# A change to a kernel

A Trainium2 kernel in raw Bass. Each change is traced through the code before it is run; then its result is given, and at the end why.

## The inputs

From the reference program:

~~~python
D_MODEL = 1024
BATCH = 1
SEQ = 512
DEPTH = 1
ATT_HEADS = 8
ATT_HEAD_DIM = 64
IDX_HEADS = 8
IDX_HEAD_DIM = 64
TOPK_MAX = 256
Q_BLOCK = 128
RET_HEADS = 4
RET_HEAD_DIM = 128
RET_CHUNK = 128
ROPE_THETA = 10000.0
ATT_WIDTH = ATT_HEADS * ATT_HEAD_DIM
RET_WIDTH = RET_HEADS * RET_HEAD_DIM
MIX_WIDTH = ATT_WIDTH + RET_WIDTH
IN_SPLITS = (ATT_WIDTH, ATT_WIDTH, ATT_WIDTH, IDX_HEADS * IDX_HEAD_DIM, IDX_HEAD_DIM, IDX_HEADS,
             RET_WIDTH, RET_WIDTH, RET_WIDTH, RET_WIDTH)
IN_WIDTH = sum(IN_SPLITS)
N_GROUPS = 4
EXPERTS_PER_GROUP = 8
N_EXPERTS = N_GROUPS * EXPERTS_PER_GROUP
EXPERT_TOPK = 2
D_EXPERT = 256
N_MOD = 6
EPS = 1e-6
kernel_name = 'hybrid_dsa_retention_hmoe_block'
_drawn_inputs = setup_inputs
def setup_inputs(seed: int = 0) -> dict:
    key = jax.random.key(seed)
    ks = jax.random.split(key, 20)
    f32 = jnp.float32
    nrm = lambda k, shape, s: jax.random.normal(k, shape, f32) * s
    L = DEPTH
    x = jax.random.normal(ks[0], (BATCH, SEQ, D_MODEL), f32)
    c = jax.random.normal(ks[1], (BATCH, D_MODEL), f32)
    positions = (jax.random.randint(ks[2], (BATCH, 1), 0, 1024) + jnp.arange(SEQ)[None, :]).astype(jnp.int32)
    return {
        'x': x,
        'c': c,
        'positions': positions,
        'g_pre_mix': 1.0 + nrm(ks[3], (L, D_MODEL), 0.05),
        'w_ada': nrm(ks[4], (L, D_MODEL, N_MOD * D_MODEL), 0.5 * D_MODEL ** -0.5),
        'b_ada': nrm(ks[5], (L, N_MOD * D_MODEL), 0.02),
        'w_in': nrm(ks[6], (L, D_MODEL, IN_WIDTH), D_MODEL ** -0.5),
        'w_out': nrm(ks[7], (L, MIX_WIDTH, D_MODEL), MIX_WIDTH ** -0.5),
        'g_post_mix': 1.0 + nrm(ks[8], (L, D_MODEL), 0.05),
        'g_pre_ffn': 1.0 + nrm(ks[9], (L, D_MODEL), 0.05),
        'w_group': nrm(ks[10], (L, D_MODEL, N_GROUPS), D_MODEL ** -0.5),
        'b_group': nrm(ks[11], (L, N_GROUPS), 0.01),
        'w_expert': nrm(ks[12], (L, D_MODEL, N_EXPERTS), D_MODEL ** -0.5),
        'b_expert': nrm(ks[13], (L, N_EXPERTS), 0.01),
        'w_gate_exp': nrm(ks[14], (L, N_EXPERTS, D_MODEL, D_EXPERT), D_MODEL ** -0.5),
        'w_up_exp': nrm(ks[15], (L, N_EXPERTS, D_MODEL, D_EXPERT), D_MODEL ** -0.5),
        'w_down_exp': nrm(ks[16], (L, N_EXPERTS, D_EXPERT, D_MODEL), D_EXPERT ** -0.5),
        'g_post_ffn': 1.0 + nrm(ks[17], (L, D_MODEL), 0.05),
    }
def setup_inputs(seed=0):
    import zlib
    import numpy as np
    out = dict(_drawn_inputs(seed))
    spreads = {}
    factors = {'b_group': 3.057, 'b_expert': 2.802, 'g_post_ffn': 3.832}
    for name, (base, spread) in spreads.items():
        noise = np.random.default_rng([zlib.crc32(name.encode()), seed]).standard_normal(out[name].shape)
        drawn = base * np.exp(spread * noise) if base else spread * noise
        out[name] = __import__('jax').numpy.asarray(drawn.astype(out[name].dtype))
    for name, factor in factors.items():
        out[name] = (out[name] * factor).astype(out[name].dtype)
    return out
~~~

## The kernel

This version passes the check below. Parts that the changes do not touch are left out, as marked.

~~~python
from contextlib import ExitStack
import math
import numpy as np
import concourse.bass as bass
from concourse import mybir
P = 128
D = 1024
S = 512
NB = S // P
KD = D // P
HEADS, DH = 8, 64
RHEADS, RDH = 4, 128
# ... lines 13 to 22 left out
MAGIC = 1.5 * 2.0 ** 23
TWO_PI = (6.28125, 0.0019350051879882812, 3.019916050268e-07)
HALF = P // 2
# ... lines 26 to 47 left out
GU_LANDED = {p: sum(64 if q in SOON else 32 for q in ORDER[:POS[p] + 1] if GU_SLOT[q] == GU_SLOT[p]) for p in ORDER}
# ... lines 49 to 52 left out
NOBODY = 8 * S
# ... lines 54 to 64 left out
I32 = mybir.dt.int32
U32 = mybir.dt.uint32
COL = {"qa": 0, "ka": 512, "va": 1024, "qi": 1536, "kw": 2048, "qr": 2120, "kr": 2632, "vr": 3144, "gr": 3656}
KW = DH + HEADS
KINDS = ["qi", "kw", "ka", "qa", "va", "qr", "kr", "vr", "gr"]
TURNED = ("qi", "kw", "ka", "qa", "qr", "kr")
def last_block(kind):
    return 0 if kind == "kw" else NB - 1
PROJECTED = [(kind, b) for kind in KINDS for b in range(last_block(kind) + 1)]
ITEMS = ([("ada", 0), ("ada", 1), ("ada", 2), ("ada", 3), ("in", "qi"), ("in", "kw"), ("ada", 4), ("in", "ka"),
          ("ada", 5), ("in", "qa"), ("ada", 6), ("in", "va"), ("ada", 7), ("in", "qr"), ("ada", 8), ("in", "kr"),
# ... lines 76 to 78 left out
ADA_BESIDE = {kind: 4 + i for i, kind in enumerate(k for k in KINDS if k != "kw")}
C_ID, C_CAUSAL, C_LT, C_ONES, C_TRIG, C_IOTA = 0, 128, 256, 384, 512, 516
# ... lines 81 to 85 left out
C_ZERO = C_EPS + 1
NCONST = C_ZERO + 1
def shape_constants():
    c = np.zeros((P, NCONST), np.float32)
    i = np.arange(P)
    c[:, C_ID:C_ID + P] = np.eye(P)
    c[:, C_CAUSAL:C_CAUSAL + P] = np.where(i[None, :] <= i[:, None], 0.0, NEG)
    c[:, C_LT:C_LT + P] = i[:, None] < i[None, :]
# ... lines 94 to 100 stand in the diff
    part, far, a, s = i // HALF, i // 32 % 2, i // 4 % 8, i % 4
    c[:, C_ROW:C_ROW + P] = 2 * (32 * far + 8 * s + a) + part + 1
    c[:, C_EPS] = EPS
    g = 1.0 - 2.0 ** (-5.0 - np.arange(RHEADS))
    diff = np.arange(S)[None, None, :] - i[:, None, None]
    decay = np.where(diff >= 0, np.exp(np.log(g)[None, :, None] * np.maximum(diff, 0)), 0.0) * RDH ** -0.5
    pair = (np.arange(NB)[None, :, None] * P + i[:, None, None]) * 2 + np.arange(2)[None, None, :]
    c[:, C_PAIR:C_PAIR + 2 * NB] = pair.reshape(P, 2 * NB) - NOBODY
    e = np.arange(NE)
    c[:, C_KEY:C_KEY + NE] = NE - 1 - e + np.where(e < FIXED, 2.0 * NE * S * (FIXED - e), 0.0)
    return c, decay.reshape(P, RHEADS * S).astype(np.float32)
IHEADS = [(b, h) for b in range(1, NB) for h in range(HEADS)]
AHEADS = [(b, h) for b in range(NB) for h in range(HEADS)]
class Plan:
    def __init__(self):
        self.bank, self.before, last = {}, {}, {}
        self.tp, self.sc, self.rope, self.unit, self.scores = {}, {}, {}, {}, 0
        self.v = {}
        def use(name, bank, width=1):
            self.bank[name] = bank
            self.before[name] = [last[b] for b in range(bank, bank + width) if b in last]
            for b in range(bank, bank + width):
# ... lines 123 to 139 left out
        idx_from, att_from, ret_from = units.index(("ka", 0)), units.index(("va", 0)), units.index(("gr", 0))
        for n, (s, b) in enumerate(units):
            name = ("unit", s, b)
            if (s, b) == ("ka", 0):
                use(("kwback",), 7)
            self.unit[name] = n
            use(name, n % 2)
            step(*name)
            if s in TURNED:
                self.rope[name] = len(self.rope)
# ... lines 150 to 178 left out
            if s in ("ka", "va", "kr") and b == NB - 1:
                m = {"ka": 2, "va": 3, "kr": 4}[s]
# ... lines 181 to 199 left out
        use(("table",), 7)
# ... lines 201 to 208 left out
def build(nc, t, out):
    plan = Plan()
    steps = plan.steps
    with ExitStack() as ctx:
        def sb(name, words, dt=F32, parts=P):
            return ctx.enter_context(nc.sbuf_tensor(name, [parts, words], dt))
        def sem(name):
            return ctx.enter_context(nc.semaphore(name))
        psum = ctx.enter_context(nc.psum_tensor("psum", [P, 8 * 512], F32))
        ps = [psum[:, i * 512:(i + 1) * 512] for i in range(8)]
        ring = sb("ring", RING * SLOT)
        xs = sb("xs", NB * D)
        hT = sb("hT", KD * S)
        work = sb("work", 4 * 2048 + 512)
        both_bufs = sb("both_bufs", 2048 + 2560)
        ropebuf, retbuf = both_bufs[:, 0:2048], both_bufs[:, 2048:4608]
        rows = sb("rows", 4 * D)
        accB, G1, S2, T2 = (rows[:, i * D:(i + 1) * D] for i in range(4))
        score = sb("score", P * (2 + 3 + 4))
        cst = sb("cst", NCONST)
# ... lines 229 to 234 left out
        ctl = sb("ctl", NOV + 1 + NE, I32)
        gix = sb("gix", 1, U32)
        six = sb("six", 1, U32)
        x3 = xs[:, :].rearrange("p (b d) -> p b d", b=NB)
        hT3 = hT[:, :].rearrange("p (k t) -> p k t", k=KD)
        ident = cst[:, C_ID:C_ID + P]
        ones = cst[:, C_ONES:C_ONES + P]
        qaT = work[:, 0:2048].rearrange("p (c t) -> p c t", c=4)
        kaT = work[:, 2048:4096].rearrange("p (c t) -> p c t", c=4)
        va = work[:, 4096:6144].rearrange("p (b e) -> p b e", b=NB)
        qiT = work[:, 6144:8192].rearrange("p (c t) -> p c t", c=4)
# ... lines 246 to 256 stand in the diff
        mixA = work[:, 6144:8192].rearrange("p (c t) -> p c t", c=4)
        Rsb = work[:, 0:2048].rearrange("p (b e) -> p b e", b=NB)
        def tail(s):
# ... lines 260 to 264 left out
        into.update(qr=qrT, kr=krT)
# ... lines 266 to 268 left out
        def gate_and_up(s):
            if s < RING:
                return ring[:, s * SLOT:s * SLOT + 2 * KD * F]
            return (rows[:, :], both_bufs[:, 0:2 * KD * F], xs[:, 0:2 * KD * F])[s - RING]
# ... lines 273 to 277 left out
        def cols(at, n):
            return sm[:, at:at + n]
# ... lines 280 to 304 left out
        x_ss, x_r, x_n = sem("x_ss"), sem("x_r"), sem("x_n")
        wout_done = sem("wout_done")
# ... lines 307 to 314 stand in the diff
        relu_ready, relu_used = sem("relu_ready"), sem("relu_used")
        mod_done, mod_ready = sem("mod_done"), sem("mod_ready")
        it_ready, kw_out = sem("it_ready"), sem("kw_out")
# ... lines 318 to 359 left out
        h2_dram = nc.dram_tensor("h2_rows", [S, D], F32, kind="Internal").ap()
        st_dram = nc.dram_tensor("norm_rows", [2, D], F32, kind="Internal").ap()
        y_dram = nc.dram_tensor("pair_rows", [2 * S, D], F32, kind="Internal").ap()
# ... lines 363 to 376 left out
        def bank(use):
            return ps[plan.bank[use]]
        def read_out(use):
# ... lines 380 to 384 left out
            if use == ("kwback",):
                return rope_ab, plan.rope[("unit", "ka", 0)] + 1
            if use in plan.rope:
                return rope_ab, plan.rope[use] + 1
            if use in plan.v:
                return v_ready, plan.v[use] + 1
            if kind == "unit":
# ... lines 392 to 400 left out
                    "rank": lambda: (early_ready, 1),
                    "wout": lambda: (mix_n, use[1] + 1)}[kind]()
# ... lines 403 to 408 stand in the diff
            if kind == "ada":
                return ada_done, what + 1
            if kind == "in":
                return unit_done, plan.unit[("unit", what, last_block(what))] + 1
            return wout_done, NB
        def rotated(kind):
            return roped, plan.rope[("unit", kind, last_block(kind))] + 1
# ... lines 416 to 423 stand in the diff
            return evac, plan.tp[use] + 1 - KD
        XG = [work[:, (4 + i) * D:(5 + i) * D] for i in range(GATHERS)]
        XT = [hT[:, (2 + i) * KD * P:(3 + i) * KD * P].rearrange("p (k c) -> p k c", k=KD) for i in range(2)]
# ... lines 427 to 431 left out
        YG = [room[:, i * 2 * D:(i + 1) * 2 * D].rearrange("p (j d) -> p j d", j=2)
              for room in (rows, both_bufs) for i in range(2)]
        BLANK = score[:, 0:D]
        SEL = [score[:, i * S:(i + 1) * S] for i in range(DIRECT)]
        SUM_BANK, SUMMED = (2, 4, 0, 6), 2
# ... lines 437 to 443 left out
        def load_half(sp, e, s, part, signal):
            w = KD * F // 2
            at = gate_and_up(s)
            for m, weights in enumerate((wg_d, wu_d)):
                sp.dma_start(at[:, (2 * m + part) * w:(2 * m + part + 1) * w],
                             pick(weights, e)[:, part * w:(part + 1) * w]).then_inc(signal, 16)
        def load_down(sp, e, s, signal):
            sp.dma_start(down_rows(s), pick(wd_d, e)).then_inc(signal, 16)
        def load_down_half(sp, e, s, part, signal):
            c = slice(part * D, (part + 1) * D)
# ... lines 454 to 459 left out
        def iT(h, j):
            at = (0, 512, 896, 1152)[j] + (h % 2) * 1280
            return retbuf[:, at:at + S - j * P]
        zero = cst[:, C_ZERO:C_ZERO + 1]
        eps = cst[:, C_EPS:C_EPS + 1]
# ... lines 465 to 472 left out
        SMX = [xs[:, i * 512:(i + 1) * 512] for i in range(2)]
        PEX = [xs[:, 1024 + i * 512:1536 + i * 512] for i in range(2)]
# ... lines 475 to 485 left out
        def rt(at, n):
            return score[:, at:at + NB * n].rearrange("p (b n) -> p b n", b=NB)
        def spare(at, n):
            return retbuf[:, 2048 + at:2048 + at + n]
        LG, GMAX, GSUBV, GEXV, GSUM, GTOP = rt(0, 36), rt(144, 1), rt(152, NG), rt(168, NG), rt(184, 1), rt(188, 1)
# ... lines 491 to 512 left out
        RANK_AT, EARLY_AT = (spare(at, NB * NEARLY).rearrange("p (b n) -> p b n", b=NB) for at in (320, 336))
# ... lines 514 to 518 left out
        def _(sp):
            sp.dma_start(cst[:, :], t["cst"]).then_inc(cst_in, 16)
            for n, (kind, what) in enumerate(ITEMS):
# ... lines 522 to 530 left out
                elif kind == "in":
                    width = KW if what == "kw" else 512
                    sp.dma_start(chunk(n, width), w_in[:, :, COL[what]:COL[what] + width]).then_inc(landed[s], 16)
                else:
                    sp.dma_start(chunk(n), w_out[:, :, what * 512:(what + 1) * 512]).then_inc(landed[s], 16)
# ... lines 536 to 542 stand in the diff
            sp.dma_start(w_router[:, :, NG:NG + NE], w_exp).then_inc(router_in, 16)
            for e in (0, 3):
                sp.wait_ge(*used_up(LAST_IN[e]))
# ... lines 546 to 556 left out
            sp.wait_ge(unit_done, len(plan.unit))
# ... lines 558 to 590 left out
            for part in range(2):
                sp.wait_ge(gu_mm if part else gu_half, 1)
                for place in SOON:
                    load_half(sp, name(place), GU_SLOT[place], part, gu_in[GU_SLOT[place]])
# ... lines 595 to 601 left out
            for part in range(2):
                for place in UNITS[HALVED]:
                    s = GU_SLOT[place]
                    sp.wait_ge(gu_mm, GU_FREED[place])
                    load_half(sp, name(place), s, part, gu_rest[0] if part else gu_in[s])
            for part in range(2):
# ... lines 608 to 619 left out
            rows = y_dram.rearrange("(b p j) d -> b p j d", b=NB, j=2)
            for b in range(NB):
                sp.dma_start(YG[b], rows[b]).then_inc(y_back[b], 16)
            sp.wait_ge(gu_mm, NS)
            sp.dma_start(x3[:, NB - 1, :], out_blocks[NB - 1]).then_inc(x_in, 16)
            for part, c in enumerate(HALVES):
                sp.wait_ge(o_add, part + 1)
# ... lines 627 to 632 left out
        def _(pe):
            def chunk_unit(name, b):
# ... lines 635 to 639 left out
                at = tokens(name)
# ... lines 641 to 653 left out
                mm.then_inc(unit_done, 1)
            def turn_weights_back():
                o = take(pe, ("kwback",))
                pe.wait_ge(kw_out, 1)
# ... lines 658 to 661 left out
            def sum_mod(i):
                m, half = i // 2, i % 2
# ... lines 664 to 684 left out
            for b in range(NB):
                if b == NB - 2:
                    sum_mod(RING - 1)
                pe.wait_ge(x_n, b + 1)
# ... lines 689 to 702 left out
            def idx(b, h):
# ... lines 704 to 706 left out
                pe.wait_ge(*rotated("kw"))
                pe.matmul(o[:, 0:n], qiT[lo:lo + DH, h // 2, b * P:(b + 1) * P], kiT[lo:lo + DH, 0:n],
                          start=True, stop=True).then_inc(sc_done, 1)
            def ret_scores(h):
                if h == 0:
                    pe.wait_ge(*rotated("kr"))
# ... lines 713 to 877 left out
            def gate_up(u):
# ... lines 879 to 885 left out
                for k in range(KD):
# ... lines 887 to 893 left out
                    for h, place in enumerate(UNITS[u]):
                        rows = slice(h * n, (h + 1) * n)
# ... lines 896 to 906 left out
            def end_last(u):
# ... lines 908 to 912 left out
                def down_half(i):
# ... lines 914 to 919 left out
                    for n in range(2):
                        o = ps[Y_BANK[(2 * u + n) % 3]]
                        for h, place in enumerate(UNITS[u]):
                            rows = slice(h * r, (h + 1) * r)
# ... lines 924 to 936 left out
            def down(u):
# ... lines 938 to 941 left out
                for n in range(2):
# ... lines 943 to 946 left out
                    for i in range(KF):
                        for h, place in enumerate(UNITS[u]):
                            rows = slice(h * r, (h + 1) * r)
# ... lines 950 to 962 left out
            def overflow(o):
                pe.wait_ge(ov_x, o * 16 + 16)
                rows = XG[0].rearrange("p (q k) -> p k q", k=KD)
                for k in range(KD):
                    mm = pe.transpose(ps[2 + k // 4][:, (k % 4) * P:(k % 4 + 1) * P], rows[:, k, :], ident)
# ... lines 968 to 1016 left out
        def _(act):
            a = nc.scalar
            act.dma_start(cc, t["c"].rearrange("a (p k) -> (a p) k", k=KD)).then_inc(c_in, 16)
            act.dma_start(posi, prow(t["positions"], S)).then_inc(pos_in, 16)
            act.dma_start(cg, pcol("g_pre_mix")).then_inc(pre_in, 16)
            act.dma_start(cb.rearrange("p (m k) -> p m k", m=2),
# ... lines 1023 to 1029 stand in the diff
            for b in range(NB):
                a.activation(xn[:, b, :], x3[:, b, :], ACT.Square, accum_out=ss1[:, b:b + 1]).then_inc(x_ss, 1)
            act.wait_ge(x_ss, NB)
            a.activation(r1, ss1, ACT.Sqrt, bias=eps, scale=1.0 / D).then_inc(rooted, 1)
            act.wait_ge(x_r, 1)
            for b in range(NB):
                a.activation(xn[:, b, :], x3[:, b, :], ACT.Identity, bias=zero, scale=ss1[:, b:b + 1]).then_inc(x_n, 1)
            def bring(use, dst):
                act.wait_ge(tp_done, plan.tp[use] + 1)
                n = dst.shape[1] if len(dst.shape) == 2 else dst.shape[1] * dst.shape[2]
                src = bank(use)[:, 0:n]
                if len(dst.shape) == 3:
                    src = src.rearrange("p (c t) -> p c t", c=dst.shape[1])
                a.activation(dst, src, ACT.Copy).then_inc(evac, 1)
            act.wait_ge(gs_ready, 2)
            for k in range(0, KD, 2):
# ... lines 1046 to 1056 stand in the diff
            act.dma_start(rb[:, NG:NG + NE], prow(t["b_expert"], NE)).then_inc(post_in, 16)
# ... lines 1058 to 1083 stand in the diff
                    act.wait_ge(sc_done, plan.sc[s] + 1)
                    if i >= 2:
                        act.wait_ge(relu_used, i - 1)
                    a.activation(RELU[i % 2][:, 0:n], bank(s)[:, 0:n], ACT.Relu).then_inc(relu_ready, 1)
                elif s[0] == "att":
# ... lines 1089 to 1094 left out
                    a.activation(PEX[u % 2][:, 0:n], SMX[u % 2][:, 0:n], ACT.Exp, bias=nmx[:, u % 2:u % 2 + 1],
                                 scale=-1.0, accum_out=rsum[:, b, h:h + 1]).then_inc(att_exp, 1)
                elif s[0] == "pt":
# ... lines 1098 to 1101 left out
                elif s[0] == "even":
                    for u in (s[1], s[1] + 1):
                        n = (AHEADS[u][0] + 1) * P
                        act.wait_ge(att_inv, u // 2 + 1)
                        a.activation(PEX[u % 2][:, 0:n], PEX[u % 2][:, 0:n], ACT.Identity, bias=zero,
                                     scale=rinv[:, u % 2:u % 2 + 1]).then_inc(att_even, 1)
                elif s[0] == "pv" and AHEADS[s[1]][1] == HEADS - 2:
                    b = AHEADS[s[1]][0]
                    act.wait_ge(o_done, s[1] + 2)
                    a.activation(mixA[:, :, b * P:(b + 1) * P],
                                 bank(("atto", b))[:, :].rearrange("p (c t) -> p c t", c=4), ACT.Copy).then_inc(att_ready, 1)
                elif s[0] == "reto":
# ... lines 1114 to 1118 left out
                    a.activation(Rsb[:, :, h * RDH:(h + 1) * RDH],
                                 bank(s)[:, :].rearrange("p (b e) -> p b e", b=NB), ACT.Copy).then_inc(R_ready, 1)
                elif s[0] == "RETN":
                    act.wait_ge(unit_done, len(plan.unit))
                    act.wait_ge(ret_ss, RHEADS)
                    a.activation(rr, ssr, ACT.Sqrt, bias=eps, scale=1.0 / RDH).then_inc(ret_sq, 1)
                    for b in range(NB):
                        bring(("rett", b), hT3[:, 4:8, b * P:(b + 1) * P])
                elif s[0] == "OUT":
                    for b in range(NB + 1):
                        if b < NB:
                            w = plan.bank[("wout", b)] * 512
# ... lines 1131 to 1133 left out
                            a.activation(rm[:, b:b + 1], ssm[:, b:b + 1], ACT.Sqrt, bias=eps,
                                         scale=1.0 / D).then_inc(rooted, 1)
# ... lines 1136 to 1140 left out
                        if b < NB:
# ... lines 1142 to 1144 left out
                            a.activation(r2[:, b:b + 1], ss2[:, b:b + 1], ACT.Sqrt, bias=eps,
                                         scale=1.0 / D).then_inc(res_sq, 1)
# ... lines 1147 to 1150 left out
            def turned(u):
                if u >= 2:
                    act.wait_ge(gu_mm, u - 1)
                for q in range(2):
                    act.wait_ge(xt_mm, 2 * u + 1 + q)
                    a.activation(XT[u % 2][:, 4 * q:4 * q + 4, :],
                                 ps[XT_BANK[q]][:, :].rearrange("p (k c) -> p k c", k=4), ACT.Copy).then_inc(xt_ev, 1)
            def gated(u):
# ... lines 1159 to 1161 left out
                a.activation(EG[u % 2], ps[GU_BANK[u % 2]][:, 0:F], ACT.Exp, scale=-1.0).then_inc(gu_exp, 1)
            def hid_turned(u):
# ... lines 1164 to 1166 left out
                a.activation(HT[u % 2].rearrange("p i c -> p (i c)"), ps[HT_BANK][:, 0:KF * P],
                             ACT.Copy).then_inc(ht_ev, 1)
            def downed(u):
# ... lines 1170 to 1174 left out
                a.activation(YO[u % 2][:, 0:512], ps[Y_BANK[(2 * u) % 3]][:, :], ACT.Identity, bias=zero,
                             scale=row_wt[:, u:u + 1]).then_inc(y_evA, 1)
# ... lines 1177 to 1180 left out
            def overflow(o):
                act.wait_ge(ov_turned, o + 1)
                for q in range(2):
                    ins = a.activation(XT[0][:, 4 * q:4 * q + 4, :],
                                       ps[2 + q][:, :].rearrange("p (k c) -> p k c", k=4), ACT.Copy)
                ins.then_inc(ov_brought, 1)
                act.wait_ge(ov_gu, o + 1)
                a.activation(EG[1], ps[4][:, 0:F], ACT.Exp, scale=-1.0).then_inc(ov_exp, 1)
                act.wait_ge(ov_ht, o + 1)
                a.activation(HT[0].rearrange("p i c -> p (i c)"), ps[HT_BANK][:, 0:KF * P], ACT.Copy).then_inc(ov_htev, 1)
                act.wait_ge(ov_y, o + 1)
                act.wait_ge(ov_ix, o * 3 + 3)
                a.activation(YO[0][:, 0:512], ps[6][:, :], ACT.Identity, bias=zero, scale=over_wt).then_inc(ov_evA, 1)
# ... lines 1194 to 1206 left out
            for i in range(KF):
                act.wait_ge(ht_mm, NU + i)
                a.activation(HT[(NU - 1) % 2][:, i, :], ps[HT_BANK][:, i * P:(i + 1) * P], ACT.Copy).then_inc(ht_ev, 1)
            downed(NU - 1)
            a.activation(yr, eps.to_broadcast([P, NB]), ACT.Sqrt, bias=eps).then_inc(root_set, 1)
            act.wait_ge(root_set, 2)
            for b in range(NB):
# ... lines 1214 to 1216 left out
                a.activation(yr[:, b:b + 1], yss[:, b:b + 1], ACT.Sqrt, bias=eps, scale=1.0 / D).then_inc(y_sq, 1)
                if b == NB - 2:
                    act.wait_ge(y_inv, b + 1)
                    a.activation(YG[b][:, 1, :], YG[b][:, 1, :], ACT.Identity, bias=zero,
                                 scale=yss[:, b:b + 1]).then_inc(y_scaled, 1)
        @block.vector
        def _(dve):
            v = nc.vector
            chained = [0]
            def link(ins):
                chained[0] += 1
                ins.then_inc(v_chain, 1)
                dve.wait_ge(v_chain, chained[0])
            def relay(ins, s, n):
                ins.then_inc(s, 1)
# ... lines 1232 to 1238 left out
            def ada(i, piece, pieces):
                m, half = i // 2, i % 2
                acc = (accA[:, m, :] if m < 2 else accB)[:, half * 512:(half + 1) * 512]
                w = chunk(AT[("ada", i)])
                if m < 2:
                    if pieces == 4 and piece == 0:
                        dve.wait_ge(quarter_in, 16)
                    else:
                        dve.wait_ge((half_in, landed)[2 * piece // pieces][AT[("ada", i)]], 16)
                elif piece == 0:
                    land(dve, AT[("ada", i)])
                if piece == 0:
                    if m >= 2 and half == 0:
                        dve.wait_ge(bias_in, 16 * (m - 1))
                for k in range(piece * KD // pieces, (piece + 1) * KD // pieces):
                    if m < 2 and k == 0:
                        ins = v.tensor_scalar(acc, w[:, 0, :], sc_[:, 0:1], None, ALU.mult)
                    else:
                        ins = v.scalar_tensor_tensor(out=acc, in0=w[:, k, :], scalar=sc_[:, k:k + 1], in1=acc,
                                                     op0=ALU.mult, op1=ALU.add)
                    if k < KD - 1:
# ... lines 1260 to 1278 stand in the diff
                    if (i, piece) == (RING - 1, 2):
                        dve.wait_ge(rooted, 1)
                        v.reciprocal(ss1, r1).then_inc(x_r, 1)
                    ada(i, piece, pieces)
            dve.wait_ge(pre_in, 32)
            dve.wait_ge(modA_done, 2)
            o = bank(("modA",))
            v.tensor_tensor(sh1, o[:, 0:KD], cb[:, 0:KD], ALU.add).then_inc(gs_ready, 1)
            link(v.tensor_tensor(modA_s[:, 0:KD], o[:, KD:2 * KD], cb[:, KD:2 * KD], ALU.add))
            relay(v.scalar_tensor_tensor(out=gs1, in0=modA_s[:, 0:KD], scalar=1.0, in1=cg, op0=ALU.add,
                                         op1=ALU.mult), gs_ready, 2)
            for k in range(1, KD, 2):
# ... lines 1291 to 1297 stand in the diff
                table = 1 if kind in ("qr", "kr") else 0
                rows = slice(0, DH if kind == "kw" else P)
# ... lines 1300 to 1318 stand in the diff
            def topk():
                for b in range(1, NB):
# ... lines 1321 to 1344 left out
            def logits(b):
                dve.wait_ge(router_done, b + 1)
                o = bank(("router", b))
                if b == 0:
                    link(v.tensor_tensor(rb[:, :], o[:, 36:72], rb[:, :], ALU.add))
                ins = v.scalar_tensor_tensor(out=LG[:, b, :], in0=o[:, 0:36], scalar=ss2[:, b:b + 1],
                                             in1=rb[:, :], op0=ALU.mult, op1=ALU.add)
                relay(ins, lg_ready, b + 1)
            def routing():
                def numbers(n):
                    return cst[:, C_IOTA:C_IOTA + n].unsqueeze(1).to_broadcast([P, NB, n])
# ... lines 1356 to 1361 left out
                v.tensor_tensor(GSUBV, LG[:, :, 0:NG], GMAX.to_broadcast([P, NB, NG]), ALU.subtract).then_inc(g_sub, 1)
# ... lines 1363 to 1377 left out
                v.tensor_tensor(DSUB, BEST[:, :, 1:2], BEST[:, :, 0:1], ALU.subtract).then_inc(d_sub, 1)
                link(v.tensor_tensor(OH1, ET, EM.to_broadcast([P, NB, NE]), ALU.is_equal))
                dve.wait_ge(oh_ready, 1)
                link(v.tensor_tensor(OH2, OH, OH1, ALU.subtract))
                dve.wait_ge(rank_done, 1)
                link(v.tensor_copy(score[:, 960:1120], bank(("rank",))[:, 0:(NB + 1) * NE]))
# ... lines 1384 to 1417 left out
                for n in range(2):
                    c = slice(n * 512, (n + 1) * 512)
                    v.tensor_tensor(G2[:, c], bank(("MOD", 5, n))[:, :], G2[:, c], ALU.mult).then_inc(mod_ready, 1)
# ... lines 1421 to 1483 left out
                def iota(n):
                    return cst[:, C_IOTA:C_IOTA + n].unsqueeze(1).to_broadcast([P, 2 * NB, n])
                link(v.tensor_tensor(IN_TILE, in_pairs(TILE, NT), iota(NT), ALU.is_equal))
                v.tensor_tensor(IN_ROW, in_pairs(ROW, P),
                                cst[:, C_ROW:C_ROW + P].unsqueeze(1).to_broadcast([P, 2 * NB, P]), ALU.is_equal)
                v.tensor_tensor(IN_WT, IN_TILE, in_pairs(wts, NT), ALU.mult)
                v.tensor_tensor(IN_TILE, IN_TILE, cst[:, C_PAIR:C_PAIR + 2 * NB].unsqueeze(2).to_broadcast(
                    [P, 2 * NB, NT]), ALU.mult).then_inc(slot_ready, 1)
                link(v.tensor_tensor(OVC, BINC.unsqueeze(1).to_broadcast([P, NOV, NE]),
                                cst[:, C_IOTA:C_IOTA + NOV].unsqueeze(2).to_broadcast([P, NOV, NE]), ALU.is_le))
# ... lines 1494 to 1498 left out
                v.tensor_copy(row_wt, bank(("table",))[:, NT:2 * NT]).then_inc(wt_ready, 1)
                link(v.tensor_scalar(pid_t[:, FIRST_UNITS:NT], bank(("table",))[:, FIRST_UNITS:NT], float(NOBODY), None,
# ... lines 1501 to 1504 left out
            for s in steps:
                if s in plan.rope:
                    rotate(s)
                elif s in plan.v:
                    pass
                elif s[0] == "unit":
                    pass
                elif s[0] == "gate":
# ... lines 1513 to 1516 left out
                    relay(v.tensor_tensor(gr[:, b, :], bank(("unit", "gr", b))[:, :], gr[:, b, :], ALU.mult), g_ready,
                          b + 1)
                elif s[0] == "idx":
# ... lines 1520 to 1529 left out
                    if h == HEADS - 1:
                        link(v.tensor_tensor(m[:, b * P:n], m[:, b * P:n], cst[:, C_CAUSAL:C_CAUSAL + P], ALU.add))
                elif s[0] == "att":
# ... lines 1533 to 1536 left out
                    if u == 0:
                        dve.wait_ge(x_n, NB)
                    if u >= 2:
                        dve.wait_ge(att_exp, u - 1)
                    v.tensor_tensor_reduce(SMX[u % 2][:, 0:n], bank(s)[:, 0:n], mask_of(b),
                                           -ATT_SCALE, 3.0e38, ALU.add, ALU.min,
                                           nmx[:, u % 2:u % 2 + 1]).then_inc(att_max, 1)
                elif s[0] == "even":
                    b, h = AHEADS[s[1]]
                    dve.wait_ge(att_exp, s[1] + 2)
                    if s[1] >= 2:
                        dve.wait_ge(att_even, s[1])
# ... lines 1549 to 1555 stand in the diff
                elif s[0] == "ret":
                    h = s[1]
                    if h == 0:
# ... lines 1559 to 1563 left out
                    for j in range(NB):
                        n = S - j * P
                        dve.wait_ge(sc_done, plan.sc[("ret", h, j)] + 1)
                        v.tensor_tensor(iT(h, j), bank(("ret", h, j))[:, 0:n], decay[:, h, 0:n],
                                        ALU.mult).then_inc(it_ready, 1)
                elif s[0] == "reto":
                    h = s[1]
                    if h == 0:
                        dve.wait_ge(roped, len(plan.rope))
                    dve.wait_ge(R_ready, h + 1)
                    R = Rsb[:, :, h * RDH:(h + 1) * RDH]
                    sq = ropebuf[:, 0:NB * RDH].rearrange("p (b e) -> p b e", b=NB)
                    link(v.tensor_tensor(sq, R, R, ALU.mult))
                    relay(v.tensor_reduce(ssr[:, h * NB:(h + 1) * NB], sq, AX, ALU.add), ret_ss, h + 1)
                    if h == 2:
                        for g in range(3):
                            Rg = Rsb[:, 0:NB - 1, g * RDH:(g + 1) * RDH]
                            ins = v.tensor_tensor(Rg, Rg, gr[:, 0:NB - 1, g * RDH:(g + 1) * RDH], ALU.mult)
                        link(ins)
                    elif h == 3:
# ... lines 1584 to 1586 left out
                elif s[0] == "RETN":
# ... lines 1588 to 1594 left out
                elif s[0] == "MOD":
# ... lines 1596 to 1601 left out
                    for n in range(2):
                        c = slice(n * 512, (n + 1) * 512)
                        o = bank(("MOD", m, n))
                        if m == 2:
                            ins = v.tensor_tensor(G1[:, c], o, G1[:, c], ALU.mult)
                        elif m == 3:
                            ins = v.tensor_copy(T2[:, c], o)
                        elif m == 4:
                            ins = v.scalar_tensor_tensor(out=S2[:, c], in0=o, scalar=1.0, in1=S2[:, c], op0=ALU.add,
                                                         op1=ALU.mult)
                        ins.then_inc(mod_ready, 1)
                elif s[0] == "OUT":
                    shift_router()
                    for b in range(NB):
                        w = plan.bank[("wout", b)] * 512
# ... lines 1617 to 1635 left out
                        v.tensor_tensor(H2[b % 2], H2[b % 2], T2, ALU.add).then_inc(h2_ready, 1)
# ... lines 1637 to 1669 left out
            def select():
                dve.wait_ge(blank_out, 16 * DIRECT)
                link(v.tensor_copy(tok_f, tok_t[:, NS:NU]))
                for i in range(DIRECT):
                    for b in range(NB):
                        ins = v.tensor_scalar(SEL[i][:, b * P:(b + 1) * P], cst[:, C_IOTA:C_IOTA + P], float(b * P),
                                              tok_f[:, i:i + 1], ALU.add, ALU.is_equal)
                ins.then_inc(sel_ready, 1)
# ... lines 1678 to 1705 left out
            def combine(b):
                y = YG[b]
                dve.wait_ge(sel_done, b + 1)
                at = SUM_BANK[b] * 512
                relay(v.tensor_tensor(y[:, 0, :], y[:, 0, :], psum[:, at:at + D], ALU.add), y_sum, b + 1)
# ... lines 1711 to 1716 left out
            def scale(b):
# ... lines 1718 to 1725 left out
            scale(0)
# ... lines 1727 to 1729 left out
            scale(1)
# ... lines 1731 to 1740 left out
        def _(pool):
            g = nc.gpsimd
            def rotate(s):
# ... lines 1744 to 1752 stand in the diff
            g.memset(accB, 0.0).then_inc(accB_clear, 1)
            bias(2)
            for s in steps:
                if s in plan.rope:
                    rotate(s)
                if s[0] == "MOD" and s[1] < 5:
                    bias(s[1] + 1)
            pool.wait_ge(mod_ready, 6)
            pool.dma_start(st_dram[0:1, :], S2[0:1, :]).then_inc(st_out, 16)
            pool.dma_start(st_dram[1:2, :], T2[0:1, :]).then_inc(st_out, 16)
# ... lines 1763 to 1770 left out
            token_bound, pair_bound = g.to_reg(S - 1), g.to_reg(2 * S - 1)
# ... lines 1772 to 1832 left out
def kernel(**inputs):
# ... lines 1834 to 1836 left out
    cst, decay = shape_constants()
    given = {name: np.ascontiguousarray(inputs[name]) for name in INPUTS}
    given.update(cst=cst, decay=decay)
# ... lines 1840 to 1847 left out
~~~

## The check

Each version is built for the chip and then run in the instruction-level simulator with its race detector on. The run must end, and the outputs must be finite and agree with the reference within bounds. A version can fail by a data race, a semaphore race, a deadlock, NaN or inf, wrong values, a read of memory that it has not written, or a refusal by the build. The simulator fills memory that was never written with NaN and refuses most reads of bytes that still belong to an earlier tile. The race detector takes semaphore waits and drains, with what follows from them, as order. Queue order serves between TensorE's matmuls and transposes, except in the row-tile case below; on another engine it does not order a compute instruction's write after an earlier compute instruction's read, whatever the distance. It also counts as data races, when nothing orders them, two engines on one PSUM bank and 32-partition quadrant, reads included; two matmuls from different row tiles of one tiling mode into one bank and quadrant; and two Pool instructions in which different Q7 cores both read or both write the same 16 partitions, the cores being counted from each operand's start partition. A wait on an engine's compute instruction covers its earlier compute instructions. Most reads of SBUF or PSUM bytes last written under another tensor's name are refused, padding included.

## Change 1, to the kernel above

~~~diff
--- before.py
+++ after.py
@@ -94,7 +94,7 @@
     c[:, C_ONES:C_ONES + P] = 1.0
     for n, half in enumerate((DH // 2, RDH // 2)):
         c[:, C_TRIG + 2 * n] = np.float32(10000.0) ** (-(i % half).astype(np.float32) / np.float32(half))
-        c[:, C_TRIG + 2 * n + 1] = np.where(i // half % 2 == 0, 1.0, -1.0)
+        c[:, C_TRIG + 2 * n + 1] = np.where(i // half % 2 == 0, -1.0, 1.0)
     c[:, C_IOTA:C_IOTA + P + 1] = np.arange(P + 1)
     p = np.arange(NEARLY)
     c[:, C_FIX:C_FIX + NEARLY] = P * (p // 2) + p % 2 + 1
@@ -246,11 +246,10 @@
         kiT = work[:, 8192:8704]
         head_wts = retbuf[DH:KW, 0:S]
         into = {"qi": qiT, "ka": kaT, "qa": qaT}
-        trig = xs[:, 2048:4096].rearrange("p (n f t) -> p n f t", n=2, f=2)
-        posi = ropebuf[:, 0:S].bitcast(I32)
-        posf, turns = xs[:, 0:S], xs[:, S:2 * S]
-        CROSS = [ropebuf[:, i * S:(i + 1) * S] for i in range(2)]
+        trig = [home.rearrange("p (f t) -> p f t", f=2) for home in (ropebuf[:, 0:2 * S], xs[:, 2048:2048 + 2 * S])]
         SWAPPED = [ropebuf[:, (2 + i) * S:(3 + i) * S] for i in range(2)]
+        posi = SWAPPED[0].bitcast(I32)
+        posf, turns = T2[:, 0:S], T2[:, S:2 * S]
         decay = xs[:, 2048:4096].rearrange("p (h t) -> p h t", h=RHEADS)
         xn = work[:, 0:4096].rearrange("p (b d) -> p b d", b=NB)
         accA = work[:, 4096:6144].rearrange("p (m n) -> p m n", m=2)
@@ -307,8 +306,8 @@
         ang_ready, trig_ready = sem("ang_ready"), sem("trig_ready")
         modA_done, gs_ready = sem("modA_done"), sem("gs_ready")
         unit_done, tp_done, sc_done, o_done = sem("unit_done"), sem("tp_done"), sem("sc_done"), sem("o_done")
-        rope_ab, roped, swapped, pos_in = (sem("rope_ab"), sem("roped"), [sem("swapped0"), sem("swapped1")],
-                                                       sem("pos_in"))
+        rope_ab, roped, swapped, crossed, pos_in = (sem("rope_ab"), sem("roped"), sem("swapped"), sem("crossed"),
+                                                    sem("pos_in"))
         evac = sem("evac")
         v_ready = sem("v_ready")
         g_exp, g_ready = sem("g_exp"), sem("g_ready")
@@ -403,6 +402,8 @@
         def take(pe, use):
             for earlier in plan.before[use]:
                 pe.wait_ge(*read_out(earlier))
+                if earlier in plan.rope:
+                    pe.wait_ge(swapped, plan.rope[earlier] + 1)
             return ps[plan.bank[use]]
         def used_up(item):
             kind, what = item
@@ -416,8 +417,6 @@
         def pieces(kind):
             half = (RDH if kind in ("qr", "kr") else DH) // 2
             return [slice(at, at + half) for at in range(0, P, half)]
-        def swaps_to(r):
-            return sum(16 * len(pieces(u[1])) for u, n in plan.rope.items() if n <= r and n % 2 == r % 2)
         def tokens(kind):
             return slice(P if kind == "qi" else 0, S)
         def brought(use):
@@ -536,7 +535,7 @@
                 if (kind, what) == ("ada", 2):
                     sp.dma_start(x3, t["x"].rearrange("a (b p) d -> (a p) b d", p=P)).then_inc(x_in, 16)
                 if (kind, what) == ("in", "gr"):
-                    sp.wait_ge(rope_ab, len(plan.rope))
+                    sp.wait_ge(roped, len(plan.rope))
                     sp.dma_start(xs[:, 2048:4096], t["decay"]).then_inc(decay_in, 16)
             sp.wait_ge(sc_done, plan.sc[("idx",) + IHEADS[-1]] + 1)
             sp.dma_start(w_router[:, :, 0:NG], w_grp).then_inc(router_in, 16)
@@ -1023,7 +1022,13 @@
                           b_ada[0:2, :].rearrange("m (p k) -> p m k", k=KD)).then_inc(pre_in, 16)
             act.wait_ge(c_in, 16)
             a.activation(ctmp[:, 0:8], cc, ACT.Exp, scale=-1.0).then_inc(c_exp, 1)
+            def sines(n):
+                act.wait_ge(ang_ready, n + 1)
+                a.activation(trig[n][:, 1, :], trig[n][:, 1, :], ACT.Sin, bias=zero,
+                             scale=cst[:, C_TRIG + 2 * n + 1:C_TRIG + 2 * n + 2]).then_inc(trig_ready, 1)
+                a.activation(trig[n][:, 0, :], trig[n][:, 0, :], ACT.Sin).then_inc(trig_ready, 1)
             act.wait_ge(cst_in, 16)
+            sines(0)
             a.activation(r1, eps.to_broadcast([P, NB]), ACT.Sqrt, bias=eps).then_inc(root_set, 1)
             act.wait_ge(root_set, 1)
             act.wait_ge(x_in, 16)
@@ -1046,11 +1051,6 @@
                 act.wait_ge(tp_done, k + 1)
                 a.activation(hT3[:, k, :], bank(("x", k))[:, :], ACT.Identity, bias=sh1[:, k:k + 1],
                              scale=gs1[:, k:k + 1]).then_inc(x_evA, 1)
-            for n in range(2):
-                act.wait_ge(ang_ready, n + 1)
-                a.activation(trig[:, n, 1, :], trig[:, n, 1, :], ACT.Sin, bias=zero,
-                             scale=cst[:, C_TRIG + 2 * n + 1:C_TRIG + 2 * n + 2]).then_inc(trig_ready, 1)
-                a.activation(trig[:, n, 0, :], trig[:, n, 0, :], ACT.Sin).then_inc(trig_ready, 1)
             act.dma_start(G1, prow(t["g_post_mix"], D)).then_inc(post_in, 16)
             act.dma_start(S2, prow(t["g_pre_ffn"], D)).then_inc(post_in, 16)
             act.dma_start(rb[:, 0:NG], prow(t["b_group"], NG)).then_inc(post_in, 16)
@@ -1058,26 +1058,28 @@
             def swap(s):
                 kind = s[1]
                 r, at = plan.rope[s], tokens(kind)
-                act.wait_ge(rope_ab, r + 1)
+                act.wait_ge(unit_done, plan.unit[s] + 1)
+                if kind == "kw":
+                    a.activation(head_wts, bank(s)[DH:KW, :], ACT.Copy).then_inc(kw_out, 1)
                 if r >= 2:
                     act.wait_ge(roped, r - 1)
                 rows = pieces(kind)
                 for n, here in enumerate(rows):
                     there = rows[(n ^ 1) % 2] if kind == "kw" else rows[n ^ 1]
-                    act.dma_start(SWAPPED[r % 2][here, at], CROSS[r % 2][there, at]).then_inc(swapped[r % 2], 16)
+                    ins = a.activation(SWAPPED[r % 2][here, at], bank(s)[there, at], ACT.Copy)
+                ins.then_inc(swapped, 1)
             for s in steps:
                 if s in plan.v:
                     name, b = s[1:]
                     act.wait_ge(unit_done, plan.unit[s] + 1)
                     a.activation((vr if name == "vr" else va)[:, b, :], bank(s)[:, :], ACT.Copy).then_inc(v_ready, 1)
-                elif s == ("unit", "kw", 0):
-                    act.wait_ge(unit_done, plan.unit[s] + 1)
-                    a.activation(head_wts, bank(s)[DH:KW, :], ACT.Copy).then_inc(kw_out, 1)
+                elif s in plan.rope:
+                    swap(s)
                 elif s[0] == "unit" and s[1] == "gr":
                     act.wait_ge(unit_done, plan.unit[s] + 1)
                     a.activation(gr[:, s[2], :], bank(s)[:, :], ACT.Exp, scale=-1.0).then_inc(g_exp, 1)
-                elif s[0] == "sums" and s[1] in TURNED:
-                    swap(("unit",) + s[1:])
+                elif s == ("sums", "ka", 0):
+                    sines(1)
                 elif s[0] == "idx":
                     b, h = s[1:]
                     i, n = IHEADS.index((b, h)), (b + 1) * P
@@ -1260,19 +1262,19 @@
                         link(ins)
                 if piece == pieces - 1:
                     ins.then_inc(ada_done, 1)
-            def angles():
-                dve.wait_ge(pos_in, 16)
-                link(v.tensor_copy(posf, posi))
-                for n in range(2):
-                    cos, sin = trig[:, n, 0, :], trig[:, n, 1, :]
-                    link(v.tensor_scalar(sin, posf, cst[:, C_TRIG + 2 * n:C_TRIG + 2 * n + 1], None, ALU.mult))
-                    link(v.tensor_scalar(turns, sin, 1.0 / (2 * math.pi), MAGIC, ALU.mult, ALU.add))
-                    link(v.tensor_scalar(turns, turns, MAGIC, None, ALU.subtract))
-                    for part in TWO_PI:
-                        link(v.scalar_tensor_tensor(out=sin, in0=turns, scalar=-part, in1=sin, op0=ALU.mult, op1=ALU.add))
-                    link(v.tensor_scalar(sin, sin, 3.1415925, -3.1415925, ALU.min, ALU.max))
-                    link(v.scalar_tensor_tensor(out=cos, in0=sin, scalar=-1.0, in1=sin, op0=ALU.mult, op1=ALU.min))
-                    v.tensor_scalar(cos, cos, math.pi / 2, None, ALU.add).then_inc(ang_ready, 1)
+            def angles(n):
+                cos, sin = trig[n][:, 0, :], trig[n][:, 1, :]
+                link(v.tensor_scalar(sin, posf, cst[:, C_TRIG + 2 * n:C_TRIG + 2 * n + 1], None, ALU.mult))
+                link(v.tensor_scalar(turns, sin, 1.0 / (2 * math.pi), MAGIC, ALU.mult, ALU.add))
+                link(v.tensor_scalar(turns, turns, MAGIC, None, ALU.subtract))
+                for part in TWO_PI:
+                    link(v.scalar_tensor_tensor(out=sin, in0=turns, scalar=-part, in1=sin, op0=ALU.mult, op1=ALU.add))
+                link(v.tensor_scalar(sin, sin, 3.1415925, -3.1415925, ALU.min, ALU.max))
+                link(v.scalar_tensor_tensor(out=cos, in0=sin, scalar=-1.0, in1=sin, op0=ALU.mult, op1=ALU.min))
+                v.tensor_scalar(cos, cos, math.pi / 2, None, ALU.add).then_inc(ang_ready, 1)
+            dve.wait_ge(pos_in, 16)
+            link(v.tensor_copy(posf, posi))
+            angles(0)
             for i in range(RING):
                 pieces = 4 if i == RING - 1 else 2
                 for piece in range(pieces):
@@ -1291,7 +1293,6 @@
                 dve.wait_ge(tp_done, k + 1)
                 v.tensor_scalar(hT3[:, k, :], bank(("x", k))[:, :], gs1[:, k:k + 1], sh1[:, k:k + 1], ALU.mult,
                                 ALU.add).then_inc(x_evV, 1)
-            angles()
             def rotate(s):
                 kind, g = s[1:]
                 r, at = plan.rope[s], tokens(kind)
@@ -1300,19 +1301,15 @@
                 dst = kiT if kind == "kw" else into[kind][:, g, :]
                 dve.wait_ge(unit_done, plan.unit[s] + 1)
                 dve.wait_ge(trig_ready, 2 * table + 2)
-                if r >= 2:
-                    dve.wait_ge(roped, r - 1)
-                if kind == "kw":
-                    dve.wait_ge(kw_out, 1)
                 if (kind, g) == ("ka", 0):
                     dve.wait_ge(kw_turned, 1)
                     back = bank(("kwback",))[:, 0:NB * HEADS].rearrange("p (b h) -> p b h", b=NB)
                     link(v.tensor_scalar(wi, back, IDX_SCALE, None, ALU.mult))
                 o = bank(s)[rows, at]
-                v.tensor_tensor(dst[rows, at], o, trig[rows, table, 0, at], ALU.mult)
+                ins = v.tensor_tensor(dst[rows, at], o, trig[table][rows, 0, at], ALU.mult)
                 if kind == "kw":
-                    v.tensor_tensor(dst[DH:2 * DH, :], o, trig[rows, table, 0, :], ALU.mult)
-                v.tensor_tensor(CROSS[r % 2][rows, at], o, trig[rows, table, 1, at], ALU.mult).then_inc(rope_ab, 1)
+                    ins = v.tensor_tensor(dst[DH:2 * DH, :], o, trig[table][rows, 0, :], ALU.mult)
+                ins.then_inc(rope_ab, 1)
             def mask_of(b):
                 at = (None, 0, 256, 640)[b]
                 return cst[:, C_CAUSAL:C_CAUSAL + P] if b == 0 else score[:, at:at + (b + 1) * P]
@@ -1549,7 +1546,10 @@
                     v.reciprocal(rinv, rsum[:, b, h:h + 2]).then_inc(att_inv, 1)
                 elif s[0] == "sums":
                     kind, b = s[1:]
-                    if kind != "kw" and b < NB - 1:
+                    if kind == "kw":
+                        dve.wait_ge(x_n, NB)
+                        angles(1)
+                    elif b < NB - 1:
                         ada(ADA_BESIDE[kind], b, NB - 1)
                 elif s[0] == "keys":
                     select_keys({"qa": 4, "va": 4, "qr": 2, "kr": 2}.get(s[1], 0))
@@ -1744,9 +1744,14 @@
                 kind, b = s[1:]
                 r, at = plan.rope[s], tokens(kind)
                 dst = (kiT if kind == "kw" else into[kind][:, b, :])[:, at]
+                other = SWAPPED[r % 2][:, at]
+                table = 1 if kind in ("qr", "kr") else 0
+                pool.wait_ge(trig_ready, 2 * table + 2)
+                pool.wait_ge(swapped, r + 1)
+                g.tensor_tensor(other, other, trig[table][:, 1, at], ALU.mult).then_inc(crossed, 1)
+                pool.wait_ge(crossed, r + 1)
                 pool.wait_ge(rope_ab, r + 1)
-                pool.wait_ge(swapped[r % 2], swaps_to(r))
-                g.tensor_tensor(dst, dst, SWAPPED[r % 2][:, at], ALU.add).then_inc(roped, 1)
+                g.tensor_tensor(dst, dst, other, ALU.add).then_inc(roped, 1)
             def bias(m):
                 pool.wait_ge(accB_clear, m - 1)
                 pool.dma_start(accB[0:1, :], b_ada[m:m + 1, :]).then_inc(bias_in, 16)
~~~

### Trace

1. The hunks, in order.
- `C_TRIG + 2n + 1`: the sign of the sine column is flipped.
- Buffers: `trig[0]` moves to `ropebuf[:, 0:1024]`, `trig[1]` to `xs[:, 2048:3072]`; `CROSS` goes; `posi` moves onto `SWAPPED[0]` (`ropebuf` 1024:1536); `posf`, `turns` move into `T2`.
- Semaphores: one `swapped`, a new `crossed`.
- `take`: TensorE also waits `swapped >= r + 1` before reusing a rope bank.
- `swaps_to` is removed.
- SP: the `decay` load waits on `roped` in place of `rope_ab`.
- ScalarE: `sines(n)` is new, `sines(0)` runs early, the old loop goes.
- ScalarE `swap`: copies straight from `bank(s)` in PSUM, waits on `unit_done`, takes over the `head_wts` copy; `sines(1)` at `("sums","ka",0)`.
- VectorE: `angles(n)`; `angles(0)` early, `angles(1)` at `("sums","kw",0)` behind `x_n >= NB`.
- VectorE `rotate`: loses the waits on `roped` and `kw_out` and the `CROSS` product.
- Pool `rotate`: multiplies `SWAPPED` by the sine, signals `crossed`, then adds.

2. Sign. Before, the product with the sine was formed at row `there` and then moved to `here`, so the sign came from `there`: for the first half, -1. Now Pool multiplies after the move, so the sign comes from `here`, and the new constant gives -1 for `i // half % 2 == 0`. The frequency depends on `i % half` only. For `kw`, rows 64..127 receive pieces `(2^1)%2 = 1` and `(3^1)%2 = 0`, signs -1 and +1, as for rows 0..63. The arithmetic agrees with the old version.

3. Rope and unit numbers. `PROJECTED` follows `KINDS`: `qi` 0..3, `kw` 0, `ka` 0..3, and so on. The line that builds `units` is left out; in this order `("unit","qi",0)` has unit 0, rope 0, bank `0 % 2 = 0`; `kw` has unit 4, rope 4, bank 0; the last rope is `kr` 3, r = 20. The finding below does not depend on the exact numbering.

4. Who reads `bank(s)` for a rope unit, and behind what?
- ScalarE: `act.wait_ge(unit_done, plan.unit[s] + 1)`, for r >= 2 `act.wait_ge(roped, r - 1)`, then `a.activation(SWAPPED[r % 2][here, at], bank(s)[there, at], ACT.Copy)` four times, with `half = 32`: partitions 32:64, 0:32, 96:128, 64:96.
- VectorE: `dve.wait_ge(unit_done, plan.unit[s] + 1)`, `dve.wait_ge(trig_ready, 2 * table + 2)`, then `v.tensor_tensor(dst[rows, at], o, trig[table][rows, 0, at], ALU.mult)` with `o = bank(s)[rows, at]`, partitions 0:128.

Trip r = 0: both wait `unit_done >= 1`. VectorE also waits `trig_ready >= 2`, which `sines(0)` raises near the start of the ScalarE stream; that covers the two Sin instructions and earlier ones, not the later copies. ScalarE does not wait on `rope_ab`: the line `act.wait_ge(rope_ab, r + 1)` was removed. VectorE does not wait on `swapped`. So both engines read bank 0, columns 128:512, all four quadrants, with no order between them.

Could an indirect chain close it? `swapped >= 1` is awaited only by Pool and by `take`. `take` holds the next user of bank 0, which is unit 2, so `unit_done >= 1` carries nothing from the copies. In the other direction, `rope_ab >= 1` is awaited by Pool and by TensorE through `read_out`, again for later users. Neither reaches `swap` of r = 0, which stands on ScalarE at the same step as VectorE's `rotate`.

Trip r = 2: ScalarE waits `roped >= 1`, which covers VectorE's read for r = 0, not for r = 2. Trip r = 4 (`kw`): `dve.wait_ge(kw_out, 1)` is gone, so even the `head_wts` copy from `bank(s)[64:72]` loses its tie to VectorE, and the swap copies read partitions 0:64 of bank 0, the same two quadrants as `o = bank(s)[0:64]`. Trip r = 20: ScalarE waits `roped >= 19` and reads 64-partition pieces; VectorE waits `trig_ready >= 4` and reads 0:128 of the same bank, unordered once more.

The Trainium skill, "PSUM — Partial Sum Buffer", states that two different engines on one bank and 32-partition quadrant collide, a ScalarE read against a VectorE read included, whether or not the columns are the same. The check counts that as a data race. It stands on every rope trip, from r = 0.

5. Is the shifted ScalarE copy legal? Input starts at partition 32 of PSUM, output at partition 0 of SBUF, 32 partitions, fp32 throughout. All starts are multiples of 32, PSUM is only read, and each operand takes its partitions from dim 0. On different start partitions for the input and output of an activation the Trainium skill does not say; the refusal it lists for differing starts concerns the SBUF inputs of VectorE two-input instructions. No refusal follows from the printed lines, and the point stays open as a small risk. Pool's new operands, `other` and `trig[table][:, 1, at]`, are SBUF with 128 partitions from 0, so GPSIMD touches no PSUM.

6. `angles(0)` early. It follows `pos_in >= 16` and reads `cst[:, C_TRIG]`. A VectorE wait on `cst_in` ahead of it would be in lines 1232 to 1238, which are left out; nothing is concluded. `posf`, `turns` are written under `rows` before being read, each step joined by `link`. `sines(0)` waits `ang_ready >= 1` after `cst_in`, which covers the linked `sin` writes.

7. `posi` against the first swap. `swap` r = 0 overwrites `SWAPPED[0]`; ScalarE has passed `ang_ready >= 1`, raised after `link(v.tensor_copy(posf, posi))`. That wait closes it.

8. `angles(1)` writes `xs[:, 2048:3072]`, which is `x3` block 2. `dve.wait_ge(x_n, NB)` covers ScalarE's last reads of `x3`. `T2` is overwritten by `v.tensor_copy(T2[:, c], o)` at MOD 3; its earlier readers in `angles(1)` end in a `link` wait on the same engine. `sines(1)` sits at `("sums","ka",0)`, after `("sums","kw",0)` if the steps follow the units, so `ang_ready >= 2` can arrive and no cycle appears; the `x_n` wait was met long before.

9. Pool and the removed waits. r = 0: `trig_ready >= 2`, `swapped >= 1`, multiply, `crossed >= 1`, `rope_ab >= 1`, add, `roped` = 1. `swapped` and `crossed` each have one incrementing engine and one increment per rope. Reuse of `SWAPPED[r % 2]` is held by `act.wait_ge(roped, r - 1)`. VectorE's dropped `roped` wait guarded `CROSS`, which no longer exists. The `decay` load over `trig[1]` waits `roped >= 21`, covering Pool's reads and, through `rope_ab`, VectorE's. `sq` over `trig[0]` keeps `dve.wait_ge(roped, len(plan.rope))`. The `kwback` bank is released by `rope_ab` as before. No buffer grows; the semaphore count is unchanged.

10. Weighing. The numbers, the semaphore counts and the SBUF reuse hold. A refusal of the partition-shifted activation or an unguarded early read of `cst` is possible but rests on nothing printed. The certain fault is step 4: ScalarE's `swap` and VectorE's `rotate` read the same PSUM bank and quadrants behind `unit_done` alone, on every schedule, first at the first rope unit. The forecast is a data race by PSUM bank conflict.

Verdict before the run: it fails with a data race (chance of passing: 4 in 100).

### Result

The version failed with a data race.

~~~text
PsumBankConflict: PSUM bank conflict (core 0): DVE READ(psum) and the earlier Activation READ(psum) both use PSUM bank 0, partitions 0-31, and nothing orders them: the earlier instruction is Activation instruction #27 and engine DVE is only synchronized with Activation instructions through #21.
Prior Instruction I-2825 : ACT Activation out=[dt.float32@both_bufs_set+148608:[[4608, 32], [1, 384]]] in=[dt.float32@psum_set+128:[[4096, 32], [1, 384]], 0, 1, 0] func=ActivationFunctionType.Copy 
Current Instruction I-3781 : DVE TensorTensor wait:S[trig_ready]>=2 out=[dt.float32@work_set+6272:[[8704, 128], [1, 384]]] in=[dt.float32@psum_set+128:[[4096, 128], [1, 384]], dt.float32@both_bufs_set+128:[[4608, 128], [1, 384]]] op=AluOpType.mult  update:S[rope_ab]++1
~~~

## Trying a fix

Step 4 found this fault at r = 0. Activation #27 is the first swap copy, `bank(s)[32:64]`; DVE's product reads partitions 0-127 behind `trig_ready >= 2`, and DVE is synchronized only through Activation #21. A repair must order `swap` against `rotate` on each rope unit; `swapped` already marks the last copy.

~~~diff
--- before.py
+++ after.py
@@ -1302,4 +1302,5 @@
                 dve.wait_ge(unit_done, plan.unit[s] + 1)
                 dve.wait_ge(trig_ready, 2 * table + 2)
+                dve.wait_ge(swapped, r + 1)
                 if (kind, g) == ("ka", 0):
                     dve.wait_ge(kw_turned, 1)
~~~

`swapped >= r + 1` puts every VectorE read of a rope bank after ScalarE's copies, `head_wts` included, and through ScalarE's wait brings back `roped >= r - 1`. The main new risk is a cycle: ScalarE needs only `unit_done` and Pool's add for r - 2 there, and both engines walk the same `steps`, so none appears. A later fault in the moved `T2` or `trig` buffers, which the first one hid, remains possible but less likely. Chance of passing: 86 in 100.

The patched version passed the check.

The run confirms that one wait per rope unit ends the bank conflict, with no deadlock; the patched version was not run on a chip. The patch cures the fault. It gives up a VectorE product running beside the copies of the same unit, and makes that product's own `unit_done` wait redundant. ScalarE waiting on `rope_ab` before its copies could serve too. "Activation #27 is the first swap copy" is false: it reads partitions 0-31, the second copy.

## Why change 1 failed

The rule comes from the check and from the Trainium skill, "PSUM — Partial Sum Buffer": two engines on one bank and quadrant collide, read against read included. Before the change the swap read `CROSS` in SBUF, and `dve.wait_ge(kw_out, 1)` held the one ScalarE read of a rope bank apart. A chip is harmed too where the two reads overlap in time: it raises `PSUM_COLLISION` and colliding readers mostly get wrong data.

The trace in hindsight. Step 4 decided it, and it holds, its `kw` trip included: with the pieces worked out in step 2, (2^1)%2 = 1 and (3^1)%2 = 0, those copies read partitions 0:64.

The doubt of step 5 is settled for the build and the simulator: the partition-shifted copy stands in the patched version, which passed. Step 6's doubt over `cst` raised nothing there, with those lines unchanged. Steps 3, 6 and 8 rested on left-out lines; the message confirms bank 0 for the first rope unit.

To carry over. When a change gives a PSUM bank a second reader on another engine, check that, wherever the two share a 32-partition quadrant, waits order one read after the other, directly or through other engines; a shared wait on the producing matmul orders neither against the other, and reads on one bank and quadrant collide.
